# PSUM bank split between score chunks and projection jobs, the borrowed bank pair, and the planner's pacing of output-weight staging

A Trainium2 kernel in raw Bass, reviewed for correctness before it was run.

## The reference

~~~python
import math
import jax, jax.numpy as jnp
from jax import lax
import numpy as np
D_MODEL = 1024
BATCH = 1
SEQ = 2048
DEPTH = 1
D_MIX = 2 * D_MODEL
GROUP_W = D_MIX // 4
HEAD_DIM = 64
N_HEADS_DIFF = GROUP_W // (2 * HEAD_DIM)
DIFF_V_DIM = 2 * HEAD_DIM
N_HEADS_SB = GROUP_W // HEAD_DIM
N_HEADS_FOX = GROUP_W // HEAD_DIM
N_HEADS_MEM = 4
MEM_HEAD_DIM = GROUP_W // N_HEADS_MEM
MEM_LEN = 256
NUM_BUCKETS = 32
MAX_DISTANCE = 128
BLOCK_Q = 128
EPS = 1e-6
NEG = -1e30
COL_SIZES = (GROUP_W, GROUP_W, GROUP_W, GROUP_W, GROUP_W, GROUP_W, GROUP_W, GROUP_W, GROUP_W, N_HEADS_FOX, GROUP_W, D_MIX)
D_IN_PROJ = sum(COL_SIZES)
COL_SPLITS = tuple(int(c) for c in np.cumsum(COL_SIZES)[:-1])
kernel_name = 'hybrid_diff_stickbreak_fox_mem_block'
def _rmsnorm(x, g):
    x32 = x.astype(jnp.float32)
    y = x32 * lax.rsqrt(jnp.mean(x32 * x32, axis=-1, keepdims=True) + EPS)
    return y.astype(x.dtype) * g
def _heads(t, n):
    b, s, _ = t.shape
    return t.reshape(b, s, n, -1).transpose(0, 2, 1, 3)
def _merge(t):
    b, h, s, d = t.shape
    return t.transpose(0, 2, 1, 3).reshape(b, s, h * d)
def _to_blocks(t):
    b, h, s = t.shape[:3]
    t = t.reshape((b, h, s // BLOCK_Q, BLOCK_Q) + t.shape[3:])
    return jnp.moveaxis(t, 2, 0)
def _from_blocks(t):
    nb, b, h, bq, d = t.shape
    return jnp.moveaxis(t, 0, 2).reshape(b, h, nb * bq, d)
def _block_dist(i, s):
    q_pos = i * BLOCK_Q + jnp.arange(BLOCK_Q, dtype=jnp.int32)
    k_pos = jnp.arange(s, dtype=jnp.int32)
    return q_pos[:, None] - k_pos[None, :]
def _t5_bucket(n):
    max_exact = NUM_BUCKETS // 2
    nf = jnp.maximum(n, 1).astype(jnp.float32)
    large = max_exact + (jnp.log(nf / max_exact) / math.log(MAX_DISTANCE / max_exact)
                         * (NUM_BUCKETS - max_exact)).astype(jnp.int32)
    large = jnp.minimum(large, NUM_BUCKETS - 1)
    return jnp.where(n < max_exact, n, large)
def _diff_attention(q, k, v, rel_bias, lam):
    s = q.shape[2]
    scale = HEAD_DIM ** -0.5
    v32 = v.astype(jnp.float32)
    def block(args):
        i, qb = args
        dist = _block_dist(i, s)
        bias = rel_bias[_t5_bucket(jnp.maximum(dist, 0))]
        bias = jnp.moveaxis(bias, -1, 0).astype(jnp.float32)
        logits = jnp.einsum('bhqcd,bhkcd->bchqk', qb, k).astype(jnp.float32) * scale + bias
        logits = jnp.where(dist >= 0, logits, NEG)
        p = jax.nn.softmax(logits, axis=-1)
        a = p[:, 0] - lam * p[:, 1]
        return jnp.einsum('bhqk,bhkd->bhqd', a, v32)
    out = lax.map(block, (jnp.arange(s // BLOCK_Q), _to_blocks(q)))
    return _from_blocks(out)
def _stick_breaking(q, k, v):
    s = q.shape[2]
    scale = HEAD_DIM ** -0.5
    v32 = v.astype(jnp.float32)
    def block(args):
        i, qb = args
        strict = _block_dist(i, s) > 0
        z = jnp.einsum('bhqd,bhkd->bhqk', qb, k).astype(jnp.float32) * scale
        log_rest = jnp.where(strict, jax.nn.log_sigmoid(-z), 0.0)
        tail = lax.cumsum(log_rest, axis=3, reverse=True) - log_rest
        log_a = jax.nn.log_sigmoid(z) + tail
        a = jnp.where(strict, jnp.exp(log_a), 0.0)
        return jnp.einsum('bhqk,bhkd->bhqd', a, v32)
    out = lax.map(block, (jnp.arange(s // BLOCK_Q), _to_blocks(q)))
    return _from_blocks(out)
def _forgetting_attention(q, k, v, log_f):
    s = q.shape[2]
    scale = HEAD_DIM ** -0.5
    v32 = v.astype(jnp.float32)
    c = jnp.cumsum(log_f, axis=-1)
    def block(args):
        i, qb, cb = args
        dist = _block_dist(i, s)
        logits = jnp.einsum('bhqd,bhkd->bhqk', qb, k).astype(jnp.float32) * scale
        logits = logits + (cb[..., :, None] - c[..., None, :])
        logits = jnp.where(dist >= 0, logits, NEG)
        p = jax.nn.softmax(logits, axis=-1)
        return jnp.einsum('bhqk,bhkd->bhqd', p, v32)
    out = lax.map(block, (jnp.arange(s // BLOCK_Q), _to_blocks(q), _to_blocks(c)))
    return _from_blocks(out)
def _memory_attention(q, km, vm):
    scale = MEM_HEAD_DIM ** -0.5
    logits = jnp.einsum('bhqd,bhkd->bhqk', q, km).astype(jnp.float32) * scale
    p = jax.nn.softmax(logits, axis=-1)
    return jnp.einsum('bhqk,bhkd->bhqd', p, vm.astype(jnp.float32))
def setup_inputs(seed: int = 0) -> dict:
    key = jax.random.key(seed)
    ks = jax.random.split(key, 12)
    f32 = jnp.float32
    x = jax.random.normal(ks[0], (BATCH, SEQ, D_MODEL), f32)
    mem = jax.random.normal(ks[1], (BATCH, MEM_LEN, D_MODEL), f32)
    w_in = jax.random.normal(ks[2], (DEPTH, D_MODEL, D_IN_PROJ), f32) * D_MODEL ** -0.5
    b_forget = jax.random.uniform(ks[3], (DEPTH, N_HEADS_FOX), f32, minval=1.0, maxval=4.0)
    w_mem_kv = jax.random.normal(ks[4], (DEPTH, D_MODEL, 2 * GROUP_W), f32) * D_MODEL ** -0.5
    w_out = jax.random.normal(ks[5], (DEPTH, D_MIX, D_MODEL), f32) * D_MIX ** -0.5
    pre_norm = 1.0 + 0.05 * jax.random.normal(ks[6], (DEPTH, D_MODEL), f32)
    post_norm = 1.0 + 0.05 * jax.random.normal(ks[7], (DEPTH, D_MODEL), f32)
    mem_norm = 1.0 + 0.05 * jax.random.normal(ks[8], (DEPTH, D_MODEL), f32)
    diff_lambda = 0.1 * jax.random.normal(ks[9], (DEPTH, 4, HEAD_DIM), f32)
    diff_head_norm = 1.0 + 0.05 * jax.random.normal(ks[10], (DEPTH, DIFF_V_DIM), f32)
    rel_bias = 0.5 * jax.random.normal(ks[11], (NUM_BUCKETS, N_HEADS_DIFF), f32)
    return {'x': x, 'mem': mem, 'w_in': w_in, 'b_forget': b_forget, 'w_mem_kv': w_mem_kv,
            'w_out': w_out, 'pre_norm': pre_norm, 'post_norm': post_norm, 'mem_norm': mem_norm,
            'diff_lambda': diff_lambda, 'diff_head_norm': diff_head_norm, 'rel_bias': rel_bias}
def reference(x, mem, w_in, b_forget, w_mem_kv, w_out, pre_norm, post_norm, mem_norm,
              diff_lambda, diff_head_norm, rel_bias):
    dt = x.dtype
    b, s, _ = x.shape
    for l in range(DEPTH):
        h = _rmsnorm(x, pre_norm[l])
        proj = h @ w_in[l]
        (a_q, a_k, a_v, sb_q, sb_k, sb_v, f_q, f_k, f_v, f_logit, m_q, gate) = jnp.split(
            proj, COL_SPLITS, axis=-1)
        lam_init = 0.8 - 0.6 * math.exp(-0.3 * l)
        lam_p = diff_lambda[l].astype(jnp.float32)
        lam = (jnp.exp(jnp.sum(lam_p[0] * lam_p[1])) - jnp.exp(jnp.sum(lam_p[2] * lam_p[3]))
               + lam_init)
        qa = _heads(a_q, N_HEADS_DIFF).reshape(b, N_HEADS_DIFF, s, 2, HEAD_DIM)
        ka = _heads(a_k, N_HEADS_DIFF).reshape(b, N_HEADS_DIFF, s, 2, HEAD_DIM)
        va = _heads(a_v, N_HEADS_DIFF)
        o_a = _diff_attention(qa, ka, va, rel_bias, lam)
        o_a = _rmsnorm(o_a, diff_head_norm[l]) * (1.0 - lam_init)
        o_b = _stick_breaking(_heads(sb_q, N_HEADS_SB), _heads(sb_k, N_HEADS_SB),
                              _heads(sb_v, N_HEADS_SB))
        log_f = jax.nn.log_sigmoid((f_logit + b_forget[l]).astype(jnp.float32)).transpose(0, 2, 1)
        o_c = _forgetting_attention(_heads(f_q, N_HEADS_FOX), _heads(f_k, N_HEADS_FOX),
                                    _heads(f_v, N_HEADS_FOX), log_f)
        kv = _rmsnorm(mem, mem_norm[l]) @ w_mem_kv[l]
        km, vm = jnp.split(kv, 2, axis=-1)
        o_m = _memory_attention(_heads(m_q, N_HEADS_MEM), _heads(km, N_HEADS_MEM),
                                _heads(vm, N_HEADS_MEM))
        y = jnp.concatenate([_merge(o_a).astype(dt), _merge(o_b).astype(dt),
                             _merge(o_c).astype(dt), _merge(o_m).astype(dt)], axis=-1)
        y = y * jax.nn.silu(gate)
        x = x + _rmsnorm(y @ w_out[l], post_norm[l])
    return x
_drawn_inputs = setup_inputs
def setup_inputs(seed=0):
    import zlib
    import numpy as np
    out = dict(_drawn_inputs(seed))
    spreads = {}
    factors = {'mem_norm': 8.0, 'diff_lambda': 4.915, 'b_forget': 2.778, 'diff_head_norm': 8.0}
    for name, (base, spread) in spreads.items():
        noise = np.random.default_rng([zlib.crc32(name.encode()), seed]).standard_normal(out[name].shape)
        drawn = base * np.exp(spread * noise) if base else spread * noise
        out[name] = __import__('jax').numpy.asarray(drawn.astype(out[name].dtype))
    for name, factor in factors.items():
        out[name] = (out[name] * factor).astype(out[name].dtype)
    return out
~~~

## The kernel before

This version passed the check below.

Parts that the change does not touch are left out, as marked.

~~~python
from collections import deque
from contextlib import ExitStack
import concourse.bass as bass
import numpy as np
from concourse import mybir
ALU = mybir.AluOpType
ACT = mybir.ActivationFunctionType
AX_X = mybir.AxisListType.X
F32 = mybir.dt.float32
F16 = mybir.dt.float16
BF16 = mybir.dt.bfloat16
I32 = mybir.dt.int32
P = 128
HEAD_DIM = 64
GROUP_W = 512
PAIR_W = 128
UNITS = GROUP_W // PAIR_W
BUCKETS = 32
MAX_DISTANCE = 128
EPS = 1e-6
NEG = -1e30
LAM_INIT = 0.2
W_SCALE = 64.0
C_SCALE = (64.0, 2.0 ** -5, 2.0 ** -14)
C_ROUND = 1.5 * 2.0 ** 13
SLOTS = 5
WO_PIECE = 256
ROOT_START = float(0x5f3759df)
BANK = 512
PE_ROW = 1.03 / 2400.0
PE_LAG = 0.17
HOP, SAME = 0.08, 0.03
STACK_LOADS = {"mem": 1, "forget": 7}
EASY = 2.0
ENGINES = ("pe", "act", "dve", "pool", "sp")
KIND_ORDER = ("mem", "stick", "diff", "forget")
RANK = {
    "pe": {"gate": -0.56896, "y": 0.65716, "mix": 2.26812, "score": 3.66995, "project": 6.06207},
    "act": {"take": -0.56306, "beta": 0.18730, "job": 5.24904, "stick": 7.44050, "convert": 7.47892,
            "hi": 7.82832, "exp": 8.61381},
    "dve": {"low": 3.02114, "weigh": 3.66090, "lo_dve": 5.58491, "widen": 5.68258, "post": 5.97032,
            "near": 6.20571, "combine": 6.74865, "copy": 7.57977, "scan": 8.13881},
    "pool": {"root": 0.00000, "lo": 1.00000, "wo": 2.00000},
    "sp": {"pairs": 0.50000, "turn": 0.80000, "stacks": 0.90000, "strip": 1.00000, "sums": 2.00000,
            "store": 3.00000, "near_in": 4.00000},
}
AHEAD = {0: 0.10000, 1: 0.51500, 2: 0.58645, 3: 0.72022}
SLACK, LATE = 3.83945, 5.18846
DVE_LOW = {"mem": 0, "stick": 0, "diff": 0, "forget": 0}
S_BANKS, J_BANKS, PT_RING, SPLIT_RING, ROW_RING, ROWS = 5, 2, 5, 4, 11, 8
Q, K, V, G = range(4)
HK, HQ, LQ, LK = range(4)
COL_FORGET = 9 * GROUP_W
HEADS_FOX = GROUP_W // HEAD_DIM
COL_MEM = COL_FORGET + HEADS_FOX
COL_GATE = COL_MEM + GROUP_W
class Unit:
    def __init__(self, lane, kind, group, slot, scale):
        self.lane, self.kind, self.group, self.slot, self.scale = lane, kind, group, slot, scale
        base = 3 * GROUP_W * group + lane * P
        self.col = {Q: base, K: base + GROUP_W, V: base + 2 * GROUP_W,
                    G: COL_GATE + GROUP_W * group + lane * P}
        if kind == "mem":
            self.col[Q] = COL_MEM + lane * P
        self.has_k = kind != "mem"
UNIT = [unit for lane in range(UNITS) for unit in (
    Unit(lane, "mem", 3, 1, float(PAIR_W) ** -0.5),
    Unit(lane, "stick", 1, 0, HEAD_DIM ** -0.5),
    Unit(lane, "diff", 0, 1, HEAD_DIM ** -0.5),
    Unit(lane, "forget", 2, 0, HEAD_DIM ** -0.5),
)]
def distance_tables(width):
    dist = np.arange(width) - (P - 1)
    n = np.maximum(dist, 0)
    exact = BUCKETS // 2
    big = np.log(np.maximum(n, 1) / exact) / np.log(MAX_DISTANCE / exact) * (BUCKETS - exact)
    bucket = np.where(n < exact, n, np.minimum(exact + big.astype(np.int64), BUCKETS - 1))
    pick = (np.arange(BUCKETS)[:, None] == bucket[None, :]).astype(np.float32)
    pick[BUCKETS - 1] -= 1.0
    mask = np.where(dist < 0, np.float32(NEG), np.float32(0.0))[None, :].repeat(UNITS, 0)
    return pick, np.ascontiguousarray(mask.astype(np.float32))
def forget_masks():
    at = np.arange(P)
    head, tile = at // (P // HEADS_FOX), at % (P // HEADS_FOX)
    upto = at[:, None] <= at[None, :]
    carry = (head[:, None] == head[None, :]) & (tile[:, None] < tile[None, :])
    return np.ascontiguousarray(np.stack([upto, carry]).astype(np.float32))
class Plan:
    def __init__(self, seq, k_tiles, wo_tiles, wo_cuts):
        self.nt = nt = seq // P
        self.wo_tiles, self.wo_cuts = wo_tiles, wo_cuts
        self.k_tiles = k_tiles
        self.steps = [(t, i) for t in range(len(UNIT)) for i in range(nt)]
        self.n_steps = len(self.steps)
        self.kinds = [UNIT[t].kind for t, _ in self.steps]
        self.chunks, self.t_chunks, self.last_chunk = {}, {}, {}
        self.first_chunk = {}
        n = tau = 0
        for g, (t, i) in enumerate(self.steps):
            kind = UNIT[t].kind
# ... lines 101 to 177 left out
    def queues(self):
        nt, q = self.nt, {name: deque() for e in ENGINES for name in RANK[e]}
        stick_n = self.stick_n
        for g, (t, i) in enumerate(self.steps):
            kind = self.kinds[g]
            for ch in self.chunks[g]:
                n, m, c, w = ch
                need = [("stacks", t, i // 4)]
                if n >= S_BANKS:
                    old = n - S_BANKS
                    need.append(("weigh" if old in self.slots else "copy", old))
                if kind == "diff" and i == 0:
# ... lines 190 to 200 left out
                if kind == "stick":
                    need = [("score", n)]
                    if c + w == (i + 1) * P and n >= ROW_RING:
                        need.append(self.freed_by[n - ROW_RING])
                    if n == self.first_chunk[t]:
                        need.append(("exp", n - 1))
# ... lines 207 to 217 left out
                    q["weigh"].append((("weigh", n), ("weigh", g, ch),
                                       [("scan", n)] + ([self.freed_by[n - ROW_RING]] if n >= ROW_RING else []),
                                       0.075 + w * 0.00104, 0.08))
                else:
                    q["copy"].append((("copy", n), ("copy", g, ch),
                                      [("score", n)] + ([self.freed_by[n - ROW_RING]] if n >= ROW_RING else []),
                                      0.2 + w * 0.00104, 0.0))
            if kind != "stick":
                for m in sorted({ch[1] for ch in self.chunks[g]}):
                    q["copy"].append((("peak", g, m), ("peak", g, m), [("copy", self.last_of(g, m))]
                                      + ([("post", g - ROWS // 2)] if g >= ROWS // 2 else []), 0.17, 0.0))
                    for ch in self.chunks[g]:
                        n, r, c, w = ch
# ... lines 231 to 234 left out
            for at, ch in enumerate(self.t_chunks[g]):
# ... lines 236 to 242 left out
                else:
                    ready = ("weigh" if kind == "stick" else "exp", self.chunk_at(g, m, k0))
                split = [("turn", tau - SPLIT_RING)] if tau >= SPLIT_RING else []
                q["hi"].append((("hi", tau), ("hi", g, ch), [ready] + split, 0.10 + w * 0.00058, 0.2))
                if self.low_on_dve(g, tau):
# ... lines 248 to 250 left out
                self.low_count[tau] = len(q["lo_dve" if self.low_on_dve(g, tau) else "lo"])
                space = [("mix", tau - PT_RING)] if tau >= PT_RING else []
                q["turn"].append((("turn", tau), ("turn", g, ch), [("lo", tau)] + space,
                                  1.31, 2.7))
# ... lines 255 to 312 left out
        for t, unit in enumerate(UNIT):
# ... lines 314 to 316 left out
            if unit.kind == "diff":
                for p in self.pieces[t]:
                    need = [("wo_lo", p - 1)] if p else []
                    if p == self.pieces[t][0]:
                        need.append(("weigh", self.last_chunk[t - 1] - 1))
                    q["wo"].append((("wo_in", p), ("wo_in", p, t), need, 0.65, 3.0))
                    if p != self.pieces[t][0]:
                        q["wo"].append((("wo_out", p - 1), ("wo_out", p - 1), [("wo_lo", p - 1)], 0.65, 3.0))
                    q["wo"].append((("wo_wide", p), ("wo_wide", p), [("wo_in", p)], 0.45, 0.1))
                    q["wo"].append((("wo_hi", p), ("wo_hi", p), [("wo_wide", p)]
                                    + ([("wo_out", p - 1)] if p else []), 0.45, 0.1))
                    q["wo"].append((("wo_lo", p), ("wo_lo", p), [("wo_hi", p)], 0.65, 0.1))
                    if p == self.pieces[t][-1]:
                        q["wo"].append((("wo_out", p), ("wo_out", p), [("wo_lo", p)], 0.65, 3.0))
                need = [("score", self.last_chunk[t - 4] - 1)] if t >= 4 else []
                q["near"].append((("near", t), ("near", t), need + [("near_in", t)], 2.2, 0.1))
                need = [("near", t - 4)] if t >= 4 else []
                q["near_in"].append((("near_in", t), ("near_in", t), need, 0.6, 2.5))
            if unit.kind == "forget":
                need = [("weigh", self.last_chunk[t - 2] - 1)]
                q["sums"].append((("sums", t), ("sums", t), need, 0.55, 2.5))
        return q
    def run(self):
        q = self.queues()
        end = {("w", 0, Q): 0.0}
        on = {}
        free = dict.fromkeys(ENGINES, 0.0)
        free["sp"] = 0.6
        opened, done, jobs, part = None, 0.0, 0, 0
        attention = sum(task[3] for name in ("score", "mix") for task in q[name])
        at_attention = at_project = 0.0
        marks, proj = self.marks(q)
        step = {"qk": 3 * BANK * PE_ROW, "v": self.k_tiles // 2 * 3 * P * PE_ROW,
                "g": self.k_tiles // 2 * 3 * P * PE_ROW}
        def ready(e, task):
            at = 0.0
            for key in task[2]:
                if key not in end:
                    return None
                at = max(at, end[key] + (HOP if on.get(key) != e else SAME))
            return at
        while any(q.values()) or opened:
            best = None
            for e in ENGINES:
                pick = None
                for name, rank in RANK[e].items():
                    if name in ("gate", "project", "y") and opened:
                        continue
                    if not q[name]:
                        continue
                    task = q[name][0]
                    at = ready(e, task)
                    if at is None:
                        continue
                    if name in ("gate", "project", "y") and jobs >= J_BANKS:
                        bank = end.get(("j_free", jobs - J_BANKS))
                        if bank is None:
                            continue
                        at = max(at, bank + HOP)
                    if name in ("strip", "store"):
                        at += EASY
                    at = max(at, free[e])
                    if name == "score":
                        rank += self.behind(marks, at_attention, at_project)
                    if pick is None or (at, rank) < pick[:2]:
                        pick = (at, rank, name)
                if e == "pe" and opened:
                    rank = RANK[e]["gate" if opened[1] == "g" else "project"]
                    if pick is None or (free[e], rank) < pick[:2]:
                        pick = (free[e], rank, "part")
                if pick and (best is None or pick[0] < best[0]):
                    best = (*pick, e)
            if best is None:
                raise RuntimeError("the plan stands still")
            at, _, name, e = best
            if name in ("gate", "project"):
                what, t, kind, index = q[name].popleft()[1]
                opened, part = (jobs, "g" if what == "gate" else what, t, kind, index), 0
                self.job_of[opened[1:]] = opened
                if opened[1] == "g":
                    self.gate_job[index] = opened
                jobs += 1
                name = "part"
            if name == "part":
                what = opened[1]
                width = 1 if what == "qk" else self.k_tiles // 2
                self.orders["pe"].append(("part", opened, part, part + width))
                free["pe"] = at + step[what]
                if what != "g":
                    at_project += step[what]
                part += width
                if part == self.k_tiles:
                    self.close(q, opened, free["pe"], end, on)
                    opened = None
                continue
            key, op, _, length, lag = q[name].popleft()
            free[e] = at + length
            end[key], on[key] = at + length + lag, e
            if name == "y":
                self.y_job[op[1]] = (jobs, "y", None, None, op[1])
                self.close(q, self.y_job[op[1]], free[e], end, on)
                jobs += 1
            if name in ("score", "mix"):
                at_attention += length
            if key[0] == "j_lo":
                end["j_free", key[1]] = end[key]
                job = op[1]
                if job[1] == "g":
                    end["gate", job[4]], on["gate", job[4]] = end[key], e
                elif job[1] == "y":
# ... lines 427 to 455 left out
        q["low"].append((("j_lo", n), (name, job), need, 0.07 + w * 0.00104, 0.08))
    def marks(self, q):
        nt, each = self.nt, {}
        for name in ("score", "mix"):
            for _, op, _, length, _ in q[name]:
                each[op[1]] = each.get(op[1], 0.0) + length
        work = [0.0] * (len(UNIT) + 1)
        for _, (what, t, _, _), *_ in q["project"]:
            work[t] += self.k_tiles * 3 * (BANK if what == "qk" else P) * PE_ROW
        marks, x = [(0.0, 0.0)], 0.0
        for t in range(len(UNIT)):
            x += sum(each[g] for g in range(t * nt, t * nt + nt))
            ahead = AHEAD[(t + 1) % len(KIND_ORDER)] * work[t + 1] if t + 1 < len(UNIT) else 0.0
            marks.append((x, sum(work[:t + 1]) + ahead))
        return marks, sum(work)
    def behind(self, marks, x, y):
        for (x0, y0), (x1, y1) in zip(marks, marks[1:]):
            if x <= x1:
                return LATE if y + SLACK < y0 + (y1 - y0) * (x - x0) / max(x1 - x0, 1e-9) else 0.0
        return 0.0
def build(nc, x, mem, w_in, b_forget, w_mem_kv, w_out, pre_norm, post_norm, mem_norm,
          diff_lambda, diff_head_norm, rel_bias, pick, dmask, c_scale, f_masks, out):
    _, SEQ, D = x.shape
    KT = D // P
    NT = SEQ // P
    NC = SEQ // BANK
    D_MIX = w_out.shape[1]
    YT = D_MIX // P
    MEM_T = mem.shape[1] // P
    MEM_LEN = mem.shape[1]
    DIST_W = pick.shape[1]
    WO_CUTS = D // WO_PIECE
    plan = Plan(SEQ, KT, YT, WO_CUTS)
    assert D == KT * P and MEM_T == 2 and KT * P <= 1024
    y_dram = nc.dram_tensor("y_halves", (2, D_MIX, SEQ), F16, kind="Internal").ap()
    c_dram = nc.dram_tensor("forget_parts", (3, HEADS_FOX, SEQ), F16, kind="Internal").ap()
    dist_dram = nc.dram_tensor("bias_by_distance", (UNITS, DIST_W), F32, kind="Internal").ap()
    near_dram = nc.dram_tensor("near_bias", (UNITS, P, 2 * P), F32, kind="Internal").ap()
    wo_dram = nc.dram_tensor("out_weight_halves", (P, 2, YT, D), F16, kind="Internal").ap()
    km_dram = nc.dram_tensor("mem_keys", (UNITS, P, 2, MEM_LEN), F16, kind="Internal").ap()
    vm_dram = nc.dram_tensor("mem_values", (MEM_T, UNITS, P, 2, P), F16, kind="Internal").ap()
    w_cols = w_in[0].rearrange("(k p) n -> p k n", p=P)
    w_mem_cols = w_mem_kv[0].rearrange("(k p) n -> p k n", p=P)
    w_out_rows = w_out[0].rearrange("(k p) n -> k p n", p=P)
    with ExitStack() as ctx:
        def sb(name, shape, dt):
            return ctx.enter_context(nc.sbuf_tensor(name, shape, dt))
        def sem(name):
            return ctx.enter_context(nc.semaphore(name))
        s_bank = [ctx.enter_context(nc.psum_tensor(f"scores{b}", [P, BANK], F32)) for b in range(S_BANKS)]
        t_bank = s_bank[3:5]
        j_bank = [ctx.enter_context(nc.psum_tensor(f"job{b}", [P, BANK], F32)) for b in range(J_BANKS)]
        o_bank = ctx.enter_context(nc.psum_tensor("mixed", [P, BANK], F32))
        big = sb("big", [P, max(2 * KT * SEQ, 2 * YT * D)], F16)
        hT = big[:, 0:2 * KT * SEQ].rearrange("p (h k s) -> p h k s", h=2, k=KT)
        wo = big[:, 0:2 * YT * D].rearrange("p (h k n) -> p h k n", h=2, k=YT)
        st_len = max(6 * SEQ, 5 * 2 * D)
        stack_flat = sb("stack", [P, st_len], F16)
        stack = stack_flat[:, 0:6 * SEQ].rearrange("p (a s) -> p a s", a=6)
        planes = sb("planes", [P, 4, max(SEQ, KT * MEM_LEN)], F16)
        values = [sb(f"values{b}", [P, NT, 2, P], F16) for b in range(2)]
        rows_flat = sb("rows", [P, (ROW_RING + SPLIT_RING + PT_RING) * BANK], F32)
        rows = rows_flat[:, 0:4 * max(SEQ, 2048)].rearrange("p (r s) -> p r s", r=4)
        split_at = ROW_RING * BANK
        turned_at = split_at + SPLIT_RING * BANK
        split = [rows_flat[:, split_at + b * BANK:split_at + (b + 1) * BANK].bitcast(F16) for b in range(SPLIT_RING)]
        turned = [rows_flat[:, turned_at + b * BANK:turned_at + (b + 1) * BANK].bitcast(F16) for b in range(PT_RING)]
        ws = sb("ws", [P, 2, KT * P], F32)
        wt = sb("wt", [P, 4, 2, KT, P], F16)
        temps = sb("temps", [P, max(SLOTS * BANK, SEQ)], F32)
        hk_c = temps[:, 0:SEQ].bitcast(F16).rearrange("p (h s) -> p h s", h=2)
        ident = sb("ident", [P, P], F32)
        ident_b = sb("ident_b", [P, P], BF16)
        strict = sb("strict", [P, P], BF16)
        causal = sb("causal", [P, P], BF16)
        near_f = sb("near_f", [P, 2 * P], F32)
        near = sb("near", [P, 3, 2 * P], BF16)
        neg_lam = sb("neg_lam", [P, 1], F32)
        head_gain = sb("head_gain", [P, P], F32)
        y_halves = sb("y_out_halves", [P, 2, 2, BANK], F16)
        gate_t = sb("gate_t", [P, 2, P], F32)
        gate_s = sb("gate_s", [P, 2, P], F32)
        gate_e = gate_t[:, 0, :]
        o_copy = sb("o_copy", [P, P], F32)
        junk = sb("junk", [P, P], F32)
        y_f = sb("y_f", [P, 2, P], F32)
        mx = sb("mx", [P, ROWS, 4], F32)
        neg_max = sb("neg_max", [P, ROWS], F32)
        z_sum = sb("z_sum", [P, ROWS], F32)
        z_part = sb("z_part", [P, ROWS, 4], F32)
        rz = sb("rz", [P, 2], F32)
        sc = sb("sc", [P, 16], F32)
        root = sb("root", [P, 4], F32)
        root_i = sb("root_i", [P, 1], I32)
        eps = sb("eps", [P, 1], F32)
        one = sb("one", [P, 1], F32)
        TILES = MEM_T + NT
        X_RING, G_RING = 5, 3
        x_in = [rows_flat[:, b * D:(b + 1) * D] for b in range(X_RING)]
        x_g = [rows_flat[:, (X_RING + b) * D:(X_RING + b + 1) * D] for b in range(G_RING)]
        gain_b = [rows_flat[:, (X_RING + G_RING + b) * D:(X_RING + G_RING + b + 1) * D] for b in range(2)]
        tile_banks = [(s_bank[0], s_bank[1]), (t_bank[0], t_bank[1])]
        memT = planes[:, 0:2, 0:KT * MEM_LEN].rearrange("p h (k s) -> p h k s", k=KT)
        HALF = KT // 2
# ... lines 560 to 574 left out
        f_carry = temps[:, 6 * P:6 * P + 1]
        assert NT * HEADS_FOX == P and (X_RING + G_RING + 2) * D <= (ROW_RING + SPLIT_RING + PT_RING) * BANK
        tile_in = [sem(f"tile_in{b}") for b in range(X_RING)]
        gains_in, consts_in, pool_made, consts_made = (
# ... lines 579 to 588 left out
        F_STEPS = 11
        CONSTS = 9
        assert 2 * UNITS % 4 == Q
        MEM_JOBS = [(s, t) for s in range(2 * UNITS) for t in ((0,) if s < UNITS else range(MEM_T))]
        STRIPS = 2 * UNITS + 1
        WEIGHT_AT = 4
        LOAD_AT = 5
# ... lines 596 to 601 left out
        def mem_out(n):
            s, t = MEM_JOBS[n]
            if s < UNITS:
                return j_bank[n % 2][:, 0:MEM_LEN], km_view(n)
            return j_bank[n % 2][:, 0:P], vm_view(n)
        def halves_at(a, h):
            if a < MEM_T:
# ... lines 609 to 612 left out
        def junk_lam(a):
            return y_f[:, a, 0:HEAD_DIM]
        logits = s_bank[2][:, 0:P]
        with nc.Block() as block:
            @block.sync
# ... lines 618 to 921 left out
        def split_done(eng, tau):
            eng.wait_ge(low_dve if plan.low_on_dve(step_of[tau], tau) else low_pool, plan.low_count[tau])
        turned_in = [sem(f"turned_in{b}") for b in range(PT_RING)]
        j_full, j_hi, j_free = (sem(n) for n in ("j_full", "j_hi", "j_free"))
        var_ready, root_step, post_step = (
# ... lines 927 to 933 left out
        wo_landed, wo_wide, wo_hi, wo_lo, wo_stored = (
            sem(n) for n in ("wo_landed", "wo_wide", "wo_hi", "wo_lo", "wo_stored"))
        wo_in = [sem(f"wo_in{k}") for k in range(YT)]
        y_in = [sem(f"y_landed{b}") for b in range(2)]
        out_full = sem("out_full")
# ... lines 939 to 941 left out
        WO_PIECES = YT * WO_CUTS
        assert SEQ <= stage and 2 * WO_PIECE <= BANK
        yl = [flat.rearrange("p (h k s) -> p h k s", h=2, k=YT) for flat in (
            planes.rearrange("p a s -> p (a s)")[:, 0:YT * 4 * P], rows_flat[:, 0:YT * 2 * P].bitcast(F16))]
        out_banks = [(s_bank[0], s_bank[1]), (t_bank[0], t_bank[1]), (j_bank[0], j_bank[1])]
        LAST_READ = max(job[0] for job in plan.job_of.values())
        LAST_TAU = max(tau for cuts in plan.t_chunks.values() for tau, *_ in cuts)
        N_G = plan.n_steps
        KINDS = [UNIT[t].kind for t, _ in plan.steps]
        SOFT = [g for g in range(N_G) if KINDS[g] != "stick"]
        ROW_OF = {}
# ... lines 953 to 955 left out
        DIFF_STEP = {g: n for n, g in enumerate([g for g in range(N_G) if KINDS[g] == "diff"])}
        DIFF_TAU = {tau: at for at, tau in enumerate(tau for g in DIFF_STEP for tau, *_ in plan.t_chunks[g])}
        STACKED = [16 * sum(STACK_LOADS.get(u.kind, 4) for u in UNIT[:t + 1]) for t in range(len(UNIT))]
        COEF = 4
        POST = {"stick": 1, "forget": 3, "mem": 3, "diff": 5}
        VAR, ROOT = 3, 13
# ... lines 962 to 965 left out
        Y_GROUPS = N_G // 4
        STORE = 16
        KM = values[1][:, 2:4].rearrange("p a b c -> p (a b c)").rearrange("p (h s) -> p h s", h=2)
# ... lines 969 to 973 left out
        def scored(n, c0, c1):
            at = n % ROW_RING * BANK
            return rows_flat[:, at + c0:at + c1]
        def row_free(eng, n):
            if n >= ROW_RING:
                what, tau = plan.freed_by[n - ROW_RING]
                if what == "lo":
                    split_done(eng, tau)
                else:
                    eng.wait_ge(combined, DIFF_TAU[tau] + 1)
        def halves_of(tau, h, w):
            return split[tau % SPLIT_RING][:, h * w:(h + 1) * w]
        def turned_landed(eng, tau):
            eng.wait_ge(turned_in[tau % PT_RING], 16 * (tau // PT_RING + 1))
        def col(g, m):
            return slice((2 * g + m) % ROWS, (2 * g + m) % ROWS + 1)
        def mixed(g):
            return plan.t_chunks[g][-1][0] + 1
        def last_group_job(t, c):
            return plan.job_of["qk", t, K if UNIT[t].has_k else Q, c][0]
        def job_out(j):
            n, what, t, kind, index = j
            bank = j_bank[n % J_BANKS]
            if what == "qk":
                scale = (UNIT[t].scale if kind == Q else 1.0) / W_SCALE
# ... lines 999 to 1009 left out
        with nc.Block() as block:
            @block.sync
            def _(sp):
# ... lines 1013 to 1043 left out
                def out_weights():
# ... lines 1045 to 1052 left out
                    for k in range(YT):
                        sp.dma_start(wo[:, :, k], wo_dram[:, :, k]).then_inc(wo_in[k], 16)
                    split_done(sp, LAST_TAU)
                    src = y_dram[:, :, 2 * P:4 * P].rearrange("h (k f) s -> f h k s", f=P)
                    for h in range(2):
                        sp.dma_start(yl[1][:, h], src[:, h]).then_inc(y_in[1], 16)
                for op, *args in plan.orders["sp"]:
# ... lines 1060 to 1081 left out
                    if op == "turn":
                        tau, m, k0, tiles = args[1]
                        split_done(sp, tau)
                        if tau >= PT_RING:
                            sp.wait_ge(pv_done, tau - PT_RING + 1)
                        sp.dma_start_transpose(
                            turned[tau % PT_RING][:, 0:2 * tiles * P].rearrange("p (k q) -> p k q", q=P),
                            split[tau % SPLIT_RING][:, 0:2 * tiles * P]).then_inc(turned_in[tau % PT_RING], 16)
                        if tau == LAST_TAU:
                            out_weights()
# ... lines 1092 to 1100 left out
            def _(pe):
                def bank_of(j):
                    n = j[0]
                    if n >= J_BANKS:
                        pe.wait_ge(j_free, n - J_BANKS + 1)
                    return j_bank[n % J_BANKS]
                def part(j, k0, k1):
                    n, what, t, kind, index = j
                    if k0 == 0:
# ... lines 1110 to 1112 left out
                        bank_of(j)
                    bank = j_bank[n % J_BANKS]
                    if what == "qk":
                        dst = bank[:, :]
# ... lines 1117 to 1128 left out
                def scores(g, n, m, c, w):
                    t, i = plan.steps[g]
                    kind = KINDS[g]
                    if n == plan.chunks[g][0][0]:
# ... lines 1133 to 1138 left out
                        if kind == "mem" and i == 0:
                            pe.wait_ge(mem_landed, 32 * (UNIT[t].lane + 1))
                    if n >= S_BANKS:
                        q = n - S_BANKS
                        if q in plan.stick_at:
                            pe.wait_ge(weighed, plan.stick_at[q] + 1)
                        else:
                            pe.wait_ge(s_free, soft_count(q + 1))
                    bank = s_bank[n % S_BANKS]
                    parts = []
                    if kind == "mem":
# ... lines 1150 to 1172 left out
                def mix(g, tau, m, k0, tiles, first, end):
# ... lines 1174 to 1181 left out
                    for k in range(tiles):
                        for q, (a, b) in enumerate(((0, 0), (0, 1), (1, 0))):
                            last = nc.tensor.matmul(
                                o_bank[:, m * HEAD_DIM:m * HEAD_DIM + wide],
                                turned[tau % PT_RING][:, (a * tiles + k) * P:(a * tiles + k + 1) * P],
                                v[:, k0 + k, b, m * HEAD_DIM:m * HEAD_DIM + wide],
                                start=(first and k == 0 and q == 0), stop=(end and k == tiles - 1 and q == 2),
# ... lines 1189 to 1204 left out
                for k in range(YT):
                    pe.wait_ge(wo_in[k], 16)
                    for i in range(2):
                        for n in range(2):
                            for a, b in ((0, 0), (0, 1), (1, 0)):
                                last = nc.tensor.matmul(
                                    out_banks[i][n][:, :], yl[0][:, a, k, i * P:(i + 1) * P],
                                    wo[:, b, k, n * BANK:(n + 1) * BANK], start=(k == 0 and a == b == 0),
                                    stop=(k == YT - 1 and a == 1))
                        if k == YT - 1:
                            last.then_inc(out_full, 1)
            @block.scalar
            def _(act):
# ... lines 1218 to 1234 left out
                def stick_parts(g, n, m, c, w):
# ... lines 1236 to 1238 left out
                    if n in plan.slot_turn:
                        act.wait_ge(wo_stored, 16 * plan.slot_turn[n])
                    nc.scalar.activation(slot(n, w), s_bank[n % S_BANKS][:, 0:w], ACT.Sigmoid, scale=-1.0) \
                        .then_inc(stick_u, 1)
                    z = s_bank[n % S_BANKS][:, 0:w]
                    if c + w == (plan.steps[g][1] + 1) * P:
                        row_free(act, n)
                        nc.scalar.activation(scored(n, w - 1, w), z[:, w - 1:w], ACT.Sigmoid).then_inc(stick_edge, 1)
                def stick_weights(g, n, m, c, w):
                    act.wait_ge(stick_u, plan.stick_at[n] + 1)
                    act.wait_ge(stick_edge, plan.edges[n])
                    z = s_bank[n % S_BANKS][:, 0:w]
                    nc.scalar.activation(z, z, ACT.Sigmoid).then_inc(stick_beta, 1)
                for op, *args in plan.orders["act"]:
# ... lines 1253 to 1268 left out
                    if op == "hi":
# ... lines 1270 to 1276 left out
                        else:
                            act.wait_ge(probs_ready, soft_count(n + 1))
                        if tau >= SPLIT_RING:
                            turned_landed(act, tau - SPLIT_RING)
                        nc.scalar.copy(halves_of(tau, 0, w), scored(n, 0, w)).then_inc(split_hi, 1)
                    if op == "take":
# ... lines 1283 to 1287 left out
                    if op == "exp":
                        n, m, c, w = args[1]
                        mine = scored(n, 0, w)
                        act.wait_ge(max_ready, ROW_OF[g, m] + 1)
                        r = (2 * g + m) % ROWS
                        nc.scalar.activation(mine, mine, ACT.Exp, bias=neg_max[:, r:r + 1],
                                             accum_out=z_part[:, r, c // BANK:c // BANK + 1]) \
                            .then_inc(probs_ready, 1)
            @block.gpsimd
            def _(pool):
# ... lines 1298 to 1313 left out
                for op, *args in plan.orders["pool"]:
                    g = args[0]
                    p = args[0]
                    k, at = p // WO_CUTS, slice(p % WO_CUTS * WO_PIECE, (p % WO_CUTS + 1) * WO_PIECE)
                    if op == "wo_in":
                        t = args[1]
                        if p == plan.pieces[t][0]:
# ... lines 1321 to 1347 left out
            def _(dve):
# ... lines 1349 to 1360 left out
                def stick_chunk(g, n, m, c, w):
# ... lines 1362 to 1365 left out
                    if not first:
                        dve.wait_ge(stick_sum, at)
                    nc.vector.tensor_tensor_scan(out=u[:, ::-1], data0=u[:, ::-1], data1=s_bank[n % S_BANKS][:, 0:w],
                                                 initial=1.0 if first else temps[:, after:after + 1],
                                                 op0=ALU.mult, op1=ALU.bypass).then_inc(stick_sum, 1)
                def weigh(g, n, m, c, w):
# ... lines 1372 to 1377 left out
                    dve.wait_ge(stick_sum, at + 1)
                    nc.vector.tensor_tensor(mine, s_bank[n % S_BANKS][:, 0:keys], temps[:, after:after + keys], ALU.mult) \
                        .then_inc(weighed, 1)
                def soft_chunk(g, n, m, c, w):
                    r = (2 * g + m) % ROWS
                    dve.wait_ge(s_full, n + 1)
                    row_free(dve, n)
                    nc.vector.tensor_scalar(scored(n, 0, w), s_bank[n % S_BANKS][:, 0:w], 1.0,
                                            -3.0e38, ALU.mult, ALU.max,
                                            accum_out=mx[:, r, c // BANK:c // BANK + 1]).then_inc(s_free, 1)
                def row_max(g, m):
                    mine = [ch for ch in plan.chunks[g] if ch[1] == m]
                    r = (2 * g + m) % ROWS
                    dve.wait_ge(s_free, soft_count(mine[-1][0] + 1))
                    nc.vector.tensor_reduce(neg_max[:, r:r + 1], mx[:, r, 0:len(mine)], AX_X, ALU.max,
                                            negate=True).then_inc(max_ready, 1)
                def sum_rows(g, heads):
                    r, cuts = 2 * g % ROWS, len([ch for ch in plan.chunks[g] if ch[1] == 0])
                    return nc.vector.tensor_reduce(z_sum[:, r:r + heads], z_part[:, r:r + heads, 0:cuts], AX_X,
                                                   ALU.add)
# ... lines 1398 to 1444 left out
                def post(g):
# ... lines 1446 to 1454 left out
                    elif kind in ("forget", "mem"):
                        heads = 2 if kind == "forget" else 1
                        wide = P // heads
                        r = 2 * g % ROWS
                        dve.wait_ge(o_copied, g + 1)
                        sum_rows(g, heads).then_inc(post_step, 1)
# ... lines 1461 to 1514 left out
        PAIRS = NT // 2
# ... lines 1516 to 1524 left out
        OUT_STEPS = 6
        with nc.Block() as block:
# ... lines 1527 to 1552 left out
            def _(pe):
                for i in range(2, NT):
# ... lines 1555 to 1559 left out
                    for n in range(2):
                        for k in range(YT):
                            for a, b in ((0, 0), (0, 1), (1, 0)):
                                last = nc.tensor.matmul(
                                    out_banks[i % 3][n][:, :], y[:, a, k, (i % 2) * P:(i % 2 + 1) * P],
                                    wo[:, b, k, n * BANK:(n + 1) * BANK], start=(k == 0 and a == b == 0),
                                    stop=(k == YT - 1 and a == 1))
                    last.then_inc(out_full, 1)
# ... lines 1568 to 1607 left out
NAMES = ["x", "mem", "w_in", "b_forget", "w_mem_kv", "w_out", "pre_norm", "post_norm", "mem_norm",
         "diff_lambda", "diff_head_norm", "rel_bias"]
def kernel(**inputs):
# ... lines 1611 to 1617 left out
    args = [nc.dram_tensor(name, a.shape, mybir.dt.from_np(a.dtype), kind="ExternalInput").ap()
            for name, a in arrays.items()]
    shape = arrays["x"].shape
    args.append(nc.dram_tensor("out", shape, F32, kind="ExternalOutput").ap())
# ... lines 1622 to 1625 left out
~~~

## The change

The eight PSUM banks are divided anew: four score banks, three job banks and the one mixing bank, so the projection, gate and y-transpose jobs can run one deeper ahead of their drains. The pair of banks used for the prologue's transposes and for early output tiles becomes the last score bank plus the new job bank. The planner also holds back each output-weight load by 2.5 times `EASY`, so the Pool queue favours other work. The static orders and the semaphore waits are to follow from the constants.

~~~diff
--- before.py
+++ after.py
@@ -46,9 +46,9 @@
 }
 AHEAD = {0: 0.10000, 1: 0.51500, 2: 0.58645, 3: 0.72022}
 SLACK, LATE = 3.83945, 5.18846
 DVE_LOW = {"mem": 0, "stick": 0, "diff": 0, "forget": 0}
-S_BANKS, J_BANKS, PT_RING, SPLIT_RING, ROW_RING, ROWS = 5, 2, 5, 4, 11, 8
+S_BANKS, J_BANKS, PT_RING, SPLIT_RING, ROW_RING, ROWS = 4, 3, 5, 4, 11, 8
 Q, K, V, G = range(4)
 HK, HQ, LQ, LK = range(4)
 COL_FORGET = 9 * GROUP_W
 HEADS_FOX = GROUP_W // HEAD_DIM
@@ -372,8 +372,10 @@
                         bank = end.get(("j_free", jobs - J_BANKS))
                         if bank is None:
                             continue
                         at = max(at, bank + HOP)
+                    if name == "wo" and task[0][0] == "wo_in":
+                        at += 2.5 * EASY
                     if name in ("strip", "store"):
                         at += EASY
                     at = max(at, free[e])
                     if name == "score":
@@ -502,10 +504,10 @@
             return ctx.enter_context(nc.sbuf_tensor(name, shape, dt))
         def sem(name):
             return ctx.enter_context(nc.semaphore(name))
         s_bank = [ctx.enter_context(nc.psum_tensor(f"scores{b}", [P, BANK], F32)) for b in range(S_BANKS)]
-        t_bank = s_bank[3:5]
         j_bank = [ctx.enter_context(nc.psum_tensor(f"job{b}", [P, BANK], F32)) for b in range(J_BANKS)]
+        t_bank = [s_bank[3], j_bank[2]]
         o_bank = ctx.enter_context(nc.psum_tensor("mixed", [P, BANK], F32))
         big = sb("big", [P, max(2 * KT * SEQ, 2 * YT * D)], F16)
         hT = big[:, 0:2 * KT * SEQ].rearrange("p (h k s) -> p h k s", h=2, k=KT)
         wo = big[:, 0:2 * YT * D].rearrange("p (h k n) -> p h k n", h=2, k=YT)
~~~

## The check

The check is the build for the chip, then a run in the instruction-level simulator with its race detector on. The run must end, and the outputs must be finite and agree with the reference within bounds. The ways it can end:

A. it passes
B. a data race: two accesses to the same memory (SBUF, PSUM or DRAM) that nothing orders, a PSUM bank conflict among them
C. a semaphore race: a wait that different increments can meet, or an increment or clear that is not ordered with a wait and can change what the wait sees
D. deadlock or hang: instructions wait on each other for ever, whether the build finds the cycle, the simulator stops, or the run times out
E. NaN or inf turns up in an output or on the way
F. wrong values: finite, but they differ from the reference by more than the check allows
G. a read of memory that was never written or still holds another tile's data, or an access out of bounds
H. the build refuses the kernel: no space, an operand or instruction that the hardware rules do not allow, or a check of the builder such as low-precision accumulation
I. the chip stops the program with an error

## The review, before the run

**Space.** `S_BANKS + J_BANKS + 1` is 4 + 3 + 1 = 8 banks of 2 KiB. This fills PSUM exactly, as 5 + 2 + 1 did. No SBUF shape changes.

**Score banks.** Chunk n waits for chunk n-4, by `pe.wait_ge(weighed, plan.stick_at[q] + 1)` or `pe.wait_ge(s_free, soft_count(q + 1))`. The plan asks for the same through `old = n - S_BANKS`. The ring is shorter, so its waits are stricter. `SLOTS` stays 5, and any slot reuse that leaned on the bank wait is covered more tightly. A soft row of four chunks frees each bank at its copy, so four banks cannot close a cycle.

**Job banks during the main loop.** Job n waits `pe.wait_ge(j_free, n - J_BANKS + 1)`. The drains are appended to the single FIFO `q["low"]` in job order, so the count names the right job. Three jobs may now be undrained. A two-deep gate buffer that relied on the old depth would be exposed, but those lines are not shown.

**Prologue.** `tile_banks` becomes (s0, s1) and (s3, j2). Memory jobs use `j_bank[n % 2]`, that is j0 and j1, and `logits` uses s2. These are disjoint, and the main loop is a later Block.

**Planner.** The new `at += 2.5 * EASY` changes only modelled times and therefore orders. Needs are unchanged and each engine still picks only ready tasks. A standstill or a new hang is unlikely.

**Output tail of the second Block.** This place deserves the least trust. After the planned orders, PE computes output tiles i = 0 and 1 into `out_banks[0]` and `out_banks[1]`.

- Before the change, `out_banks[1]` was s3 and s4. The last score reads reach PE through copy, peak, exp, hi, lo, turn and `turned_in`, so no extra wait was needed.
- Now `out_banks[1][1]` is `j_bank[2]`, whose readers are the ACT and DVE drains of jobs.

Which job used that bank last can be counted modulo 3:

| Jobs | Count |
|---|---|
| Q | 16 units x 4 = 64 |
| K | 12 x 4 = 48 |
| V | 12 x 16 = 192 |
| gates | 256 |
| y | 256, one per step |

The total is 816, so the last job is 815, and 815 % 3 = 2. If y were one job per four steps, the total would be 624, again ending on residue 2. The last job must be a y job, because it follows the last post. So the final y transpose sits in `j_bank[2]`, the very bank the tail overwrites.

PE issues that transpose and goes on to the tail. The visible wait there is `pe.wait_ge(wo_in[k], 16)`; a `y_in[0]` wait is presumably in the omitted lines. Neither would cover the drain:

- `out_weights()` is issued at `tau == LAST_TAU`, before the last mix and so before the last y job.
- `LAST_READ` is taken from `plan.job_of`, while y jobs are kept in `y_job`.
- The y columns of tiles 0 and 1 belong to an earlier stored group.
- The last y job's own `bank_of` wait covers only job 812 and earlier.

Nothing visible makes PE wait for `j_free` to reach 816 before the matmul with `start=(k == 0 and a == b == 0)` into `j_bank[2]`. Nine N=512 matmuls run first, roughly 2 us warm, so values may survive by timing. The ACT and DVE reads are still unordered against the PE write. The Trainium skill page "PSUM — Partial Sum Buffer" says the hardware does not arbitrate a same-bank access by two engines and that waits must guard the bank.

A `j_free` wait may stand among the omitted lines before the tail. The old banks gave no reason for one, and the change adds none.

**Third Block.** It starts after the Block boundary, and the three pairs (s0,s1), (s3,j2), (j0,j1) are distinct. This is safe.

**Numerics.** Arithmetic and accumulation order are unchanged.

A 0.26, B 0.62, C 0.03, D 0.04, E 0.01, F 0.02, G 0.01, H 0.01, I 0.00

Forecast: B

## The result

The version failed with a data race.

~~~text
PsumBankConflict: PSUM bank conflict (core 0): PE WRITE(job2) and the earlier Activation READ(job2) both use PSUM bank 6, partitions 0-31, and nothing orders them: the earlier instruction is Activation instruction #3577 and engine PE is only synchronized with Activation instructions through #3576. Two engines may not access one 2048-byte PSUM bank within the same 32-partition quadrant at the same time, reads included and whether or not their bytes overlap (here partitions 0-127 on Activation and 0-127 on PE): the bank is one single-ported RAM per partition and the hardware does not arbitrate. On trn2 the NEFF runs to completion and NRT reports TRAINIUM_NC_ERROR_TYPE_PSUM_COLLISION (NRT_EXEC_COMPLETED_WITH_ERR, code 1004), a colliding read can return corrupted data and a colliding Activation or DVE write is mostly dropped; measured for every pairing of a PE write, an Activation read or write and a DVE read or write in one block, clean across quadrants and across banks. Order the two with a semaphore wait, or put them on different banks. (neuron-cc's scheduler fences such pairs, in a pass concourse does not run; Tile serializes the accesses to each PSUM bank.)
Prior Instruction I-43261 : ACT Activation wait:S[j_full]>=816 out=[dt.float16@y_out_halves_set+1408:[[2048, 128], [1, 128]]] in=[dt.float32@job2_set:[[512, 128], [1, 128]], 0, 1, 0] func=ActivationFunctionType.Copy  update:S[j_hi]++1
Current Instruction I-33636 :  PE Matmult out=[dt.float32@job2_set:[[512, 128], [1, 512]]] in=[dt.float16@big_set+512:[[32768, 128], [1, 512]], dt.float16@planes_set+128:[[8192, 128], [1, 128]]] start_tensor_calc=True stop_tensor_calc=False tile_size=(128, 128) tile_position=(0, 0) 
~~~

## The repair

A later version passed the same check. Against the failing version:

~~~diff
--- before.py
+++ after.py
@@ -939,19 +939,19 @@
         y_in = [sem(f"y_landed{b}") for b in range(2)]
         out_full = sem("out_full")
         stage = (SLOTS - 1) * BANK
         wo_f = temps[:, stage:stage + WO_PIECE]
         wo_h = temps[:, stage + WO_PIECE:stage + 2 * WO_PIECE].bitcast(F16).rearrange("p (h n) -> p h n", h=2)
         WO_PIECES = YT * WO_CUTS
         assert SEQ <= stage and 2 * WO_PIECE <= BANK
         yl = [flat.rearrange("p (h k s) -> p h k s", h=2, k=YT) for flat in (
             planes.rearrange("p a s -> p (a s)")[:, 0:YT * 4 * P], rows_flat[:, 0:YT * 2 * P].bitcast(F16))]
-        out_banks = [(s_bank[0], s_bank[1]), (t_bank[0], t_bank[1]), (j_bank[0], j_bank[1])]
+        out_banks = [(s_bank[0], s_bank[1]), (s_bank[2], s_bank[3]), (j_bank[0], j_bank[1])]
         LAST_READ = max(job[0] for job in plan.job_of.values())
         LAST_TAU = max(tau for cuts in plan.t_chunks.values() for tau, *_ in cuts)
         N_G = plan.n_steps
         KINDS = [UNIT[t].kind for t, _ in plan.steps]
         SOFT = [g for g in range(N_G) if KINDS[g] != "stick"]
         ROW_OF = {}
         for g in SOFT:
             for m in range(2 if KINDS[g] in ("forget", "diff") else 1):
                 ROW_OF[g, m] = len(ROW_OF)
~~~

## Why

**The fault.** The change makes the third job bank half of the borrowed pair: `t_bank = [s_bank[3], j_bank[2]]`. The unchanged line `out_banks = [(s_bank[0], s_bank[1]), (t_bank[0], t_bank[1]), (j_bank[0], j_bank[1])]` passes that pair on to the early output tiles. So `out_banks[1][1]` moved from `scores4` to `job2`. In the main loop the readers of `job2` are the drains of projection, gate and y jobs.

**Which job is last in that bank.** With 16 units and 16 row tiles the jobs are 64 Q, 48 K, 192 V, 256 gate and 256 y, which makes 816. Jobs are numbered from 0, so the last is 815, and 815 % 3 = 2. The tool's prior instruction agrees: it waits for `S[j_full]>=816`, reads 128 columns of `job2` and updates `j_hi`. Its output offset 1408 is 1024 + 384, the last 128 columns of the high half of the second `y_out_halves` buffer. It is the ACT drain of the last y job.

**The PE side.** The current instruction has its moving operand at `big_set+512`, so n = 1 with b = k = 0. Its stationary operand is at `planes_set+128`, so i = 1 and a = 0. It has `start_tensor_calc=True`. That is the tenth matmul of the tail loop at `for k in range(YT):`, after three each for (i, n) = (0, 0), (0, 1) and (1, 0).

**Why nothing orders them.** In the job ring, job n waits `pe.wait_ge(j_free, n - J_BANKS + 1)`. Job 815 therefore waits for 813, which covers jobs 0 to 812. A job 818 would have waited for 815's drain, but no such job exists. The tail writes the bank without going through `bank_of`. Its visible wait, `pe.wait_ge(wo_in[k], 16)`, concerns weight DMAs that `out_weights()` issues at `tau == LAST_TAU`. PE was ordered with ACT through #3576, and the drain is #3577.

Before the change `out_banks[1]` was `s_bank[3:5]`. The last reads of those banks come before the last mixes, which PE itself runs before the tail. The job banks of `out_banks[2]` first appear at i = 2, in the next Block.

**The repair.** Its one line sets `out_banks[1]` to `(s_bank[2], s_bank[3])`. The three pairs are now s0 to s3, j0 and j1, so no output matmul writes `job2`. This removes the PE write that conflicted, so it is a cure and not a way round the checker. The last reads of `s2` and `s3` are score copies whose results have gone through exp, split, transpose and mix before the tail. That is the ordering the old pair relied on, and the later run passed.

**What the repair leaves alone.** The delay `at += 2.5 * EASY` on `wo_in` stays in the passing version. So do the 4 and 3 bank split and `t_bank` itself, which the prologue still uses through `tile_banks`.

**Not settled.** The trace does not show which wait brought PE to #3576. It reports only the ACT read, so whether the DVE low half of the same drain was also unordered is not shown. A wait for `j_free` to reach 816 before the write to `out_banks[1][1]` would be another cure, not run.

## On a chip

It could do harm: the Trainium skill's page "PSUM — Partial Sum Buffer" says the hardware neither arbitrates nor stalls when TensorE writes a bank and quadrant that ScalarE is reading, raises `PSUM_COLLISION` (status 1004), and can give the reader wrong data, here the high half of the last y tile. Nine matmuls come before the offending one, so whether the two accesses would overlap in time is not shown. The missing order rests on the tool message and the code.

## The review in hindsight

The review was right, and named the bank, the matmul loop and the missing order. The deciding step was to follow `t_bank` into `out_banks` and count jobs: "The total is 816, so the last job is 815, and 815 % 3 = 2." The tool's `j_full>=816` and its `job2` operands bear this out, and its operand offsets match the nine earlier matmuls that the review counted.

It also checked why the old pair had needed no wait ("The last score reads reach PE through copy, peak, exp, hi, lo, turn and `turned_in`") and saw that this reason does not carry over to a job bank. It tested the visible waits one by one: `wo_in`, and the last job's own `bank_of`, which reaches only job 812.

It kept open a `j_free` wait in unseen lines, which was fair. One statement goes further than the run: "The ACT and DVE reads are still unordered" is shown for ACT only. It would follow for DVE too if the low half waits for that instruction's `j_hi`, in lines not shown.

## What to carry to other kernels

When a buffer alias is pointed at a different bank, list every user of the alias and ask, for each, who last read the new bank and which wait covers that read. A ring's reuse wait covers the drain of the job one ring depth earlier and those before it, so the drains of the last jobs are not covered by it. For a write that enters the bank from outside after the last job, look for a wait that covers that bank's last drain, or use a bank whose last read is already ordered before the write. After the last job any bank of the ring may still be draining; count job indices modulo the ring depth to see which job used a given bank last.
